# A change to a kernel

A Trainium2 kernel in Tile. Each change is traced through the code before it is run; then its result is given, and at the end why.

## The inputs

From the reference program:

~~~python
D_MODEL = 1024
BATCH = 1
SEQ = 2048
DEPTH = 1
D_MIX = D_MODEL
DN_WIDTH = D_MIX // 2
DN_HEADS = 4
DN_HEAD_DIM = DN_WIDTH // DN_HEADS
CONV_K = 4
DN_CHUNK = 64
SGU_WIDTH = D_MIX - DN_WIDTH
SGU_GROUPS = 4
SGU_GROUP_DIM = SGU_WIDTH // SGU_GROUPS
SGU_CHUNK = 128
IN_COLS = 4 * DN_WIDTH + 2 * DN_HEADS + 2 * SGU_WIDTH
MOE_GROUPS = 8
EXPERTS_PER_GROUP = 8
N_EXPERTS = MOE_GROUPS * EXPERTS_PER_GROUP
TOP_K = 2
D_EXPERT = D_MODEL // 2
MOE_BLOCK = 128
DEEPNORM_ALPHA = (2.0 * DEPTH) ** 0.25
DEEPNORM_BETA = (8.0 * DEPTH) ** -0.25
LN_EPS = 1e-5
RMS_EPS = 1e-6
kernel_name = "hybrid_deltanet_sgu_hmoe_deepnorm"
_first_inputs = setup_inputs
_narrow_inputs = setup_inputs
~~~

The reference program's inputs, by name, type and shape:

~~~text
x: float32 [1, 2048, 1024]
w_in: float32 [1, 1024, 3080]
conv_w: float32 [1, 4, 1536]
a_log: float32 [1, 4]
dt_bias: float32 [1, 4]
dn_norm_w: float32 [1, 128]
sgu_ln_g: float32 [1, 512]
sgu_ln_b: float32 [1, 512]
w_spatial: float32 [1, 4, 128, 128]
b_spatial: float32 [1, 4, 128]
w_out: float32 [1, 1024, 1024]
ln1_g: float32 [1, 1024]
ln1_b: float32 [1, 1024]
w_router_group: float32 [1, 1024, 8]
b_router_group: float32 [1, 8]
w_router_expert: float32 [1, 1024, 64]
b_router_expert: float32 [1, 64]
w_gate: float32 [1, 64, 1024, 512]
w_up: float32 [1, 64, 1024, 512]
w_down: float32 [1, 64, 512, 1024]
ln2_g: float32 [1, 1024]
ln2_b: float32 [1, 1024]
~~~

## The kernel

This version passes the check below. Parts that the changes do not touch are left out, as marked.

~~~python
from contextlib import ExitStack
import numpy as np
import concourse.bass as bass
import concourse.tile as tile
from concourse import mybir
from concourse.masks import make_identity
F32 = mybir.dt.float32
FR = mybir.dt.float32r
BF = mybir.dt.bfloat16
I32 = mybir.dt.int32
U32 = mybir.dt.uint32
AF = mybir.ActivationFunctionType
OP = mybir.AluOpType
AX = mybir.AxisListType
PSUM = bass.MemoryType.PSUM
P = 128
D = 1024
S = 2048
NT = S // P
CH = 512
NCH = S // CH
TPC = CH // P
H = 4
KD = D // P
NE = 64
DE = 512
# ... lines 27 to 29 left out
NF, NPER, PLACES = 4, 5, "ppppBbppmmmmm"
PER = len(PLACES)
PAIR, MID = PLACES.count("p"), PLACES.count("m")
LAST = NPER * (1 + MID)
UNITS = NF + NPER * PER
RING = 12, 14
# ... lines 36 to 38 left out
    at = [z for z in range(PER) if z == 0 or PLACES[z] != PLACES[z - 1]]
# ... lines 40 to 47 left out
def bc(ap, shape):
    return ap.to_broadcast(shape)
# ... lines 50 to 52 left out
class Threads:
# ... lines 54 to 56 left out
    def add(self, gen, prio, delay=0):
        s = [prio, self.t + delay, gen, True]
        self.side.append(s)
# ... lines 60 to 92 left out
class K:
    def __init__(self, tc, ins, out, scr):
        self.tc, self.nc, self.i, self.out, self.scr = tc, tc.nc, ins, out, scr
    def split(self, hi, lo, src, engine=None):
        nc = self.nc
        nc.scalar.activation(hi, src, AF.Copy)
# ... lines 99 to 104 left out
    def consts(self, pool):
        nc = self.nc
        self.ident = pool.tile([P, P], F32, name="ident")
        make_identity(nc, self.ident)
        self.half = pool.tile([P, 16], F32, name="half")
        nc.vector.memset(self.half, -0.5)
    def rpow(self, out, in_, w):
        self.nc.gpsimd.tensor_tensor(out, in_, self.half[:, :w], OP.pow)
    def mixer(self, base, keep, moe_load):
        tc, nc, I = self.tc, self.nc, self.i
        ident = self.ident
        hb = [P, H, P]
        CB = 16
        NB = P // CB
        W = TPC * H
        sh = [P, TPC, H]
# ... lines 121 to 123 left out
        def pool(ctx, name, bufs, side, space=None):
            kw = {"space": space} if space is not None else {}
            return ctx.enter_context(tc.tile_pool(name=name, bufs=bufs, side=side, reuse_waits="tile", **kw))
        fp = pool(right, "m_f", 4, "right")
        tp = pool(right, "m_t", 2, "right")
        sp = pool(right, "m_s", 2, "right")
        psall = ExitStack()
        psb = pool(psall, "m_pb", 4, "left", PSUM)
        psd = pool(psall, "m_pd", 4, "left", PSUM)
        cp = pool(left, "m_c", 1, "left")
        xp = pool(left, "m_x", 4, "left")
        wp = pool(left, "m_w", 2, "left")
        bp = pool(left, "m_b", 2, "left")
# ... lines 137 to 140 left out
        def mask(m):
            return bc(m.unsqueeze(1), hb)
        def rows(v):
            return bc(v.unsqueeze(2), hb)
        class Feed:
# ... lines 146 to 150 left out
            def load(f):
                while f.next_load < len(f.src) and f.next_load < f.next_split + f.depth:
# ... lines 153 to 156 left out
                    f.raw.append(rv)
                    f.next_load += 1
            def split(f):
                ap, n, width, dst = f.src[f.next_split]
                if dst is None:
                    hi = f.wp.tile([P, f.width], FR, tag="hi", bufs=f.parts, name="whi")[:, :n * width].rearrange("p (k n) -> p k n", k=n)
                    lo = f.wp.tile([P, f.width], FR, tag="lo", bufs=f.parts, name="wlo")[:, :n * width].rearrange("p (k n) -> p k n", k=n)
                else:
                    hi, lo = dst()
                f.load()
                self.split(hi, lo, f.raw.pop(0))
                f.out.append((hi, lo))
                f.next_split += 1
                f.load()
            def get(f):
                f.next_get += 1
                while f.next_split < min(f.limit, f.next_get + f.ahead):
                    f.split()
                return f.out.pop(0)
        GV = [(0, 4), (4, 4)]
        ORDER = list(range(16, 20)) + list(range(16))
        PART = [5, 15]
        for j in range(2):
            ORDER.insert(ORDER.index(PART[j]), 20 + j)
        def xtile():
            return (xp.tile([P, 2, CH], FR, tag="xh", name="xh"), xp.tile([P, 2, CH], FR, tag="xl", name="xl"))
        def pieces(c):
            xq = [(I["xT"][c, :, 2 * q:2 * q + 2, :], 2, CH, xtile) for q in range(4)]
            wv = [(I["w_v"][0, :, k:k + n, :], n, 260, None) for k, n in GV]
            pcs = [xq[0], wv[0], xq[1], xq[2], wv[1], xq[3]]
            pcs += [(I["w_v"][1, :, k:k + n, :], n, 260, None) for k, n in GV]
            for m in ORDER:
                pcs.append((I["w_out"][:, 2 * c + m - 20:2 * c + m - 19, :], 1, D, None) if m >= 20 else (I["w_q"][m], KD, P, None))
            return pcs
        def part_out(o, j):
            hi, lo = o.feed.get()
            nc.sync.dma_start(self.scr["w"][0][:, 2 * o.c + j, :], hi[:, 0, :].bitcast(F32))
            nc.sync.dma_start(self.scr["w"][1][:, 2 * o.c + j, :], lo[:, 0, :].bitcast(F32))
        feed = Feed(wp, [p for c in range(NCH) for p in pieces(c)], 3)
        feed.load()
        feed.split()
        feed.split()
        ones = cp.tile([P, P], F32, name="ones")
        nc.vector.memset(ones, 1.0)
        tri = cp.tile([P, P], F32, name="tri")
        nc.gpsimd.affine_select(tri, ones, pattern=[[1, P]], compare_op=OP.is_ge, fill=0.0,
                                base=0, channel_multiplier=-1)
        gts = cp.tile([P, P], F32, name="gts")
        nc.gpsimd.affine_select(gts, ones, pattern=[[-1, P]], compare_op=OP.is_gt, fill=0.0,
                                base=0, channel_multiplier=1)
        convw = cp.tile([P, 12, 4], F32, name="convw")
        nc.sync.dma_start(convw, I["conv_w"])
        alog = cp.tile([P, H], F32, name="alog")
        nc.sync.dma_start(alog, I["a_log"].partition_broadcast(P))
        dtb = cp.tile([P, H], F32, name="dtb")
        nc.sync.dma_start(dtb, I["dt_b"].partition_broadcast(P))
        sgg = cp.tile([P, H], F32, name="sgg")
        nc.sync.dma_start(sgg, I["sgu_g"])
        sgb = cp.tile([P, H], F32, name="sgb")
        nc.sync.dma_start(sgb, I["sgu_b"])
        dnw = cp.tile([P, 1], F32, name="dnw")
        nc.sync.dma_start(dnw, I["dn_w"])
        wsT = cp.tile(hb, F32, name="wsT")
        nc.sync.dma_start(wsT, I["w_sp"])
        cst = cp.tile(hb, F32, name="cst")
        nc.sync.dma_start(cst.rearrange("p g t -> p (g t)"), I["b_sp"].partition_broadcast(P))
        fill = bp.tile([P, CH + 3], I32, tag="pj", name="fill")[:, :CH]
        blk = {P: ones}
# ... lines 225 to 230 stand in the diff
        def setup():
            nc.gpsimd.affine_select(wsT, wsT, pattern=[[0, H], [1, P]], compare_op=OP.is_ge, fill=0.0,
                                    base=0, channel_multiplier=-1)
            nc.gpsimd.memset(fill, SENT)
            nc.vector.memset(carry, 0.0)
            nc.vector.memset(St[0], 0.0)
            nc.vector.memset(hpos, 0.5)
            for b in (16, 32, 64):
                t = cp.tile([P, P], F32, name=f"blk{b}")
                tv = t.rearrange("p (a c) -> p a c", c=b)
                nc.gpsimd.affine_select(tv, ones.rearrange("p (a c) -> p a c", c=b),
                                        pattern=[[-b, P // b], [0, b]], compare_op=OP.is_ge,
                                        fill=0.0, base=0, channel_multiplier=1)
# ... lines 244 to 249 stand in the diff
                nc.vector.tensor_tensor(t, t, gts, OP.mult)
                bm[b] = t
                for z in range(2):
                    hf[b, z] = cp.tile([P, 1], F32, name=f"hf{b}_{z}")
                nc.vector.tensor_reduce(hf[b, 1], t, AX.X, OP.max)
                nc.vector.tensor_scalar(hf[b, 0], hf[b, 1], -1.0, 1.0, op0=OP.mult, op1=OP.add)
            nc.gpsimd.affine_select(id16, bc(ones[:, 0:1].unsqueeze(2), [P, CB, CB]), pattern=[[1, CB], [-1, CB]],
                                    compare_op=OP.is_equal, fill=0.0, base=0, channel_multiplier=0)
            nc.scalar.activation(alog, alog, AF.Exp)
        def setup_cst():
            pr = psd.tile([P, 512], F32, tag="dn", name="prs")
            nc.tensor.matmul(pr, ones, wsT.rearrange("p g t -> p (g t)"), start=True, stop=True)
            for g in range(H):
                nc.vector.scalar_tensor_tensor(cst[:, g, :], pr[:, g * P:(g + 1) * P], sgb[:, g:g + 1], cst[:, g, :],
                                               OP.mult, OP.add)
        prefills = []
        tv = self.scr["tab"].rearrange("(p r) c -> p (r c)", p=P)
        for z in range(2):
            prefills.append((tv[:, z * 2048:(z + 1) * 2048], bc(fill.unsqueeze(1), [P, 4, 512])))
        def four(lhsT, rhs, name):
            p = psd.tile(hb, F32, tag="dn", name=name)
            for h in range(H):
                nc.tensor.matmul(p[:, h, :], lhsT(h), rhs(h), start=True, stop=True)
            return p
        def tfour(src, name):
            p = psd.tile(hb, F32, tag="dn", name=name)
            for h in range(H):
                nc.tensor.transpose(p[:, h, :], src(h), ident)
            return p
        def sumsq(pt, out4):
            sq = tp.tile(hb, F32, tag="ta", bufs=5, name="sq")
            nc.scalar.activation(sq, pt, AF.Square)
            nc.vector.tensor_reduce(out4, sq, AX.X, OP.add)
        class O:
            pass
        def xsl(t, k, s):
            return t[k // 2][:, k % 2, s]
        def xpiece(o, q):
            while len(o.xh) <= q:
                h, l = o.feed.get()
                o.xh.append(h), o.xl.append(l)
        def tokmajor(o, width, fin):
            ps = [psb.tile([P, 512], F32, tag="big", name="pz") for _ in range(TPC)]
            for k in range(KD):
                xpiece(o, k // 2)
                if k % 4 == 0:
                    hi, lo = o.feed.get()
                for t in range(TPC):
                    ts = slice(t * P, (t + 1) * P)
                    self.mm3(ps[t][:, :width], xsl(o.xh, k, ts), xsl(o.xl, k, ts), hi[:, k % 4, :], lo[:, k % 4, :],
                             k == 0, k == KD - 1)
                    yield 3 * width * 0.42
            for t in range(TPC):
                fin(t, ps[t])
        def chmajor(o, m, fin, last=False):
            if m in PART:
                part_out(o, PART.index(m))
            hi, lo = o.feed.get()
            if o.late is not None:
                o.late()
                o.late = None
            ps = psb.tile([P, 512], F32, tag="big", name="pm")
            for k in range(KD):
                self.mm3(ps, hi[:, k, :], lo[:, k, :], xsl(o.xh, k, slice(0, CH)), xsl(o.xl, k, slice(0, CH)),
                         k == 0, k == KD - 1)
                yield 650
                if last and k in (2, 3, 5) and o.feed.next_split < len(o.feed.src):
                    o.feed.split()
            fin(ps)
        def conv(o, m, out):
            def fin(ps):
                pj = bp.tile([P, CH + 3], F32, tag="pj", name="pj")
                nc.gpsimd.tensor_copy(pj[:, :3], carry[:, m, :])
                nc.scalar.activation(pj[:, 3:], ps, AF.Copy)
                nc.scalar.activation(out, ps, AF.Copy, scale=convw[:, m, 3:4])
# ... lines 325 to 335 left out
        def main_a(o, prev, side, done):
            if prev is not None:
                done(prev.vp)
            o.ba = sp.tile([P, TPC, 8], F32, tag="ba", name="ba", bufs=1)
            o.vg = [bp.tile([P, 512], F32, tag="kv", name="vg", bufs=5) for _ in range(TPC)]
# ... lines 341 to 354 left out
            o.uT = bp.tile([P, H, CH], F32, tag="G", name="uT", bufs=1)
# ... lines 356 to 360 left out
        def main_b(o, prev, side, done):
# ... lines 362 to 364 left out
            for h in range(H):
# ... lines 366 to 368 left out
                ks.append(bp.tile([P, CH], F32, tag="kv", name="kT", bufs=5))
# ... lines 370 to 373 left out
            for h in range(H):
# ... lines 375 to 377 left out
                v = bp.tile([P, CH], F32, tag="kv", name="vT", bufs=5)
                vs.append(v)
# ... lines 380 to 382 left out
            o.qT = [fp.tile([P, CH], F32, tag="qT", name="qT") for _ in range(H)]
# ... lines 384 to 389 left out
            o.zT = fp.tile([P, H, CH], F32, tag="zT", name="zT", bufs=1)
# ... lines 391 to 398 left out
        def gate_norm(o):
            o.mv, o.rs = [], []
            for t in range(TPC):
                mv = sp.tile([P, H, 2], F32, tag="mv", bufs=4, name="mv")
                for g in range(H):
                    st = sp.tile([P, 6], F32, tag="st", name="st")
                    nc.vector.bn_stats(st, o.vg[t][:, g * P:(g + 1) * P])
                    nc.vector.bn_aggr(mv[:, g, :], st)
                rs = sp.tile([P, H], F32, tag="rs", bufs=4, name="rs")
                nc.vector.tensor_scalar(rs, mv[:, :, 1], LN_EPS, None, op0=OP.add)
                self.rpow(rs, rs, H)
                o.mv.append(mv), o.rs.append(rs)
                yield 0, 500
            for t in range(TPC):
                for g in range(H):
                    gs = slice(g * P, (g + 1) * P)
# ... lines 415 to 417 left out
        def gating(o):
            for t in range(TPC):
                pm = four(lambda g: o.vg[t][:, g * P:(g + 1) * P], lambda g: wsT[:, g, :], "pmx")
                yt = tp.tile(hb, F32, tag="ta", bufs=5, name="yts")
# ... lines 422 to 425 left out
                nc.sync.dma_start(self.scr["yT"][o.c, :, 4:8, t * P:(t + 1) * P], yt)
        def gates(o):
            ba = o.ba
            g3 = sp.tile(sh, F32, tag="g3", name="g3", bufs=1)
            ab = sp.tile(sh, F32, tag="gab", name="gab", bufs=1)
            mx = sp.tile(sh, F32, tag="gmx", name="gmx", bufs=1)
            be = sp.tile(sh, F32, tag="be", name="be", bufs=1)
            bsq = o.bsq = sp.tile(sh, F32, tag="bsq", name="bsq", bufs=1)
            nc.vector.tensor_tensor(g3, ba[:, :, 4:8], bc(dtb.unsqueeze(1), sh), OP.add)
# ... lines 435 to 440 left out
            nc.vector.scalar_tensor_tensor(g3, ab, -1.0, bc(alog.unsqueeze(1), sh), OP.mult, OP.mult)
# ... lines 442 to 446 left out
            pg = psd.tile([P, 512], F32, tag="dn", name="pg")
            nc.tensor.matmul(pg[:, 0:16], tri, gf, start=True, stop=True)
            nc.tensor.matmul(pg[:, 16:32], gts, gf, start=True, stop=True)
            nc.tensor.matmul(pg[:, 32:48], ones, gf, start=True, stop=True)
            o.eg = sp.tile([P, 3, TPC, H], F32, tag="eg", name="eg")
# ... lines 452 to 454 left out
            for t in range(TPC):
                gm = tp.tile(hb, F32, tag="ta", bufs=5, name="gm")
                nc.vector.tensor_tensor(gm, mask(tri), rows(g3[:, t, :]), OP.mult)
                gms.append(gm)
            yield 500, 6500
            for t in range(TPC):
                yield from scanned(o, t)
                pd = psd.tile([P, 512], F32, tag="dn", name="pd")
                nc.tensor.matmul(pd, gts, gms[t].rearrange("p h i -> p (h i)"), start=True, stop=True)
                d = fp.tile(hb, F32, tag="dec", name="dec")
                nc.scalar.activation(d.rearrange("p h i -> p (h i)"), pd, AF.Exp)
                nc.gpsimd.affine_select(d, d, pattern=[[0, H], [1, P]], compare_op=OP.is_ge, fill=0.0,
                                        base=0, channel_multiplier=-1)
                o.dec.append(d)
                yield 860, 0
        def blocks(d):
            return d.rearrange("w b r s -> (b r) w s")
        def scanned(o, t):
            while o.prev is not None and o.prev.tiles <= t:
                yield 0, 500
        def after(s):
            while s[3]:
                yield 0, 500
        def ktrans(o, ks):
            o.kt = [fp.tile(hb, F32, tag="kt", name="kt") for _ in range(TPC)]
            rk = o.rk = sp.tile(sh, F32, tag="rk", name="rk", bufs=1)
            for t in range(TPC):
                yield from scanned(o, t)
                pt = tfour(lambda h: ks[h][:, t * P:(t + 1) * P], "ptk")
                nc.scalar.activation(o.kt[t], pt, AF.Copy)
                sumsq(pt, rk[:, t, :])
                yield 440, 5000
        def kprep(o):
            o.ktT = []
            G = o.G = bp.tile([P, TPC, H, P], F32, tag="G", name="G", bufs=1)
            Gc = sp.tile([P, W, CB], F32, tag="Gc", name="Gc", bufs=1)
            rk = o.rk
            rkf = rk.rearrange("p t h -> p (t h)")
            nc.vector.tensor_scalar(rkf, rkf, RMS_EPS, None, op0=OP.add)
            self.rpow(rkf, rkf, W)
            yield 0, 4000
            nc.vector.tensor_tensor(rkf, rkf, o.bsq.rearrange("p t h -> p (t h)"), OP.mult)
            for t in range(TPC):
                nc.vector.tensor_tensor(o.kt[t], o.kt[t], rows(rk[:, t, :]), OP.mult)
                if t % 2:
                    yield 0, 1500
            for t in range(TPC):
                p2 = tfour(lambda h: o.kt[t][:, h, :], "p2")
                kT = fp.tile(hb, F32, tag="ktT", name="ktT")
                nc.scalar.activation(kT, p2, AF.Copy)
                o.ktT.append(kT)
                yield 440, 500 if t < 3 else 0
            for t in range(TPC):
                kT = o.ktT[t]
                pk = four(lambda h: kT[:, h, :], lambda h: kT[:, h, :], "pk")
                nc.scalar.activation(G[:, t], pk, AF.Copy)
                gd = tp.tile(hb, F32, tag="ta", bufs=5, name="gd")
                nc.gpsimd.tensor_tensor(gd, G[:, t], mask(blk[CB]), OP.mult)
                nc.vector.tensor_reduce(Gc[:, t * H:(t + 1) * H, :], gd.rearrange("p h (b s) -> p h s b", s=CB), AX.X, OP.add)
                yield 870, 500 if t < 3 else 3000
            nc.sync.dma_start(blocks(self.scr["blk"][0]), Gc)
            yield 0, 3500
            L = sp.tile([P, CB, CB], F32, tag="L", name="L", bufs=1)
            nc.sync.dma_start(L, self.scr["blk"][0].rearrange("w b r s -> (w b) r s"))
            o.L = L
        def merge(o):
            yield 0, 5000
            Tt = sp.tile([P, CB, CB], F32, tag="Tt", name="Tt", bufs=1)
            nc.vector.tensor_copy(Tt, id16)
            pr = sp.tile([P, CB, CB], F32, tag="pr", name="pr", bufs=1)
            for i in range(1, CB):
                nc.vector.tensor_tensor(pr[:, :i, :i], Tt[:, :i, :i], bc(o.L[:, i:i + 1, :i], [P, i, i]), OP.mult)
                nc.vector.tensor_reduce(Tt[:, :i, i], pr[:, :i, :i], AX.X, OP.add, negate=True)
                yield 0, 1000
            Ti = sp.tile([P, CB, CB], F32, tag="L", name="Ti", bufs=1)
            nc.vector.tensor_copy(Ti, Tt.rearrange("p c i -> p i c"))
            XYc = []
            yield 0, 1000
# ... lines 533 to 585 stand in the diff
            for i in range(9 + TPC):
                for t in range(TPC):
                    if 0 <= i - t < 9:
                        pe = next(st[t])
                        yield pe, (0, 500, 0, 0)[t]
        def vprep(o, vs):
            o.vb = []
            for t in range(TPC):
                pt = tfour(lambda h: vs[h][:, t * P:(t + 1) * P], "ptv")
                v = fp.tile(hb, F32, tag="vb", name="vb")
                nc.vector.tensor_tensor(v, pt, rows(o.bsq[:, t, :]), OP.mult)
                o.vb.append(v)
                yield 440, 500
        def qprep(o):
            o.rq = rq = sp.tile([P, TPC, H], F32, tag="rq", name="rq")
            for t in range(TPC):
                pt = tfour(lambda h: o.qT[h][:, t * P:(t + 1) * P], "ptq")
                sumsq(pt, rq[:, t, :])
                yield 440, 500
            rqf = rq.rearrange("p t h -> p (t h)")
            nc.vector.tensor_scalar(rqf, rqf, RMS_EPS, float(P), op0=OP.add, op1=OP.mult)
            self.rpow(rqf, rqf, W)
            o.rq2 = sp.tile([P, TPC, H], F32, tag="rq2", name="rq2")
            nc.vector.tensor_tensor(o.rq2, rq, rq, OP.mult)
        def attn(o):
            o.at = []
            for t in range(TPC):
                tsl = slice(t * P, (t + 1) * P)
                pa = four(lambda h: o.ktT[t][:, h, :], lambda h: o.qT[h][:, tsl], "pa")
                nc.vector.tensor_tensor(o.dec[t], pa, o.dec[t], OP.mult)
                o.at.append(o.dec[t])
                yield 870, 0
        def scan(o):
            o.outs = []
            def out(t, y, ro):
                nc.vector.tensor_tensor(ro, ro, o.rq[:, t, :], OP.mult)
                nc.vector.tensor_tensor(y, y, rows(ro), OP.mult)
                yield 0, 8000
                py = tfour(lambda h: y[:, h, :], "pyt")
                yt = tp.tile(hb, F32, tag="ta", bufs=5, name="ytd")
                nc.vector.tensor_tensor(yt, py, o.zT[:, :, t * P:(t + 1) * P], OP.mult)
                yield 440, 5000
                nc.sync.dma_start(self.scr["yT"][o.c, :, 0:4, t * P:(t + 1) * P], yt)
            for t in range(TPC):
                tsl = slice(t * P, (t + 1) * P)
                S0, S1 = St[t % 2], St[(t + 1) % 2]
                pp = four(lambda h: o.ktT[t][:, h, :], lambda h: S0[:, h, :], "pp")
                R = tp.tile(hb, F32, tag="R", bufs=1, name="R")
                nc.vector.tensor_tensor(R, pp, rows(o.eg[:, 0, t, :]), OP.mult)
                nc.vector.tensor_tensor(R, o.vb[t], R, OP.subtract)
                po = four(lambda h: o.qT[h][:, tsl], lambda h: S0[:, h, :], "po")
                nc.gpsimd.tensor_tensor(o.kt[t], o.kt[t], rows(o.eg[:, 1, t, :]), OP.mult)
                yield 1740, 1500
                y = tp.tile(hb, F32, tag="o", name="o")
                nc.vector.tensor_tensor(y, po, rows(o.eg[:, 0, t, :]), OP.mult)
                pv = four(lambda h: o.T[t][:, h, :], lambda h: R[:, h, :], "pv")
                V = tp.tile(hb, F32, tag="V", bufs=1, name="V")
                nc.scalar.activation(V, pv, AF.Copy)
                yield 870, 3500
                pS = four(lambda h: o.kt[t][:, h, :], lambda h: V[:, h, :], "pS")
                for h in range(H):
                    nc.vector.scalar_tensor_tensor(S1[:, h, :], S0[:, h, :], o.eg[:, 2, t, h:h + 1], pS[:, h, :],
                                                   OP.mult, OP.add)
                p4 = four(lambda h: o.at[t][:, h, :], lambda h: V[:, h, :], "p4")
                o.tiles = t + 1
                nc.vector.tensor_tensor(y, y, p4, OP.add)
                ro = sp.tile([P, H], F32, tag="ro", name="ro")
# ... lines 653 to 656 left out
                o.outs.append(run.add(out(t, y, ro), 1, 5500))
# ... lines 658 to 673 left out
        cp2 = pool(base, "o_c", 1, "left")
        yp = pool(base, "o_y", 4, "left")
        wp2 = pool(base, "o_w", 2, "left")
        bp2 = pool(base, "o_b", 2, "left")
        sp2 = pool(base, "o_s", 1, "left")
# ... lines 679 to 689 left out
        nc.gpsimd.iota(io64, pattern=[[1, NE]], base=0, channel_multiplier=0, allow_small_or_imprecise_dtypes=True)
        rec = cp2.tile([P, NT, 2, 4], I32, name="rec")
        nc.gpsimd.iota(rec[:, :, :, 0], pattern=[[P, NT], [0, 2]], base=0, channel_multiplier=1)
        nc.gpsimd.iota(rec[:, :, :, 2], pattern=[[2 * P, NT], [1, 2]], base=0, channel_multiplier=2)
# ... lines 694 to 698 left out
        nc.gpsimd.affine_select(lts, onesb, pattern=[[1, P]], compare_op=OP.is_gt, fill=0.0,
                                base=0, channel_multiplier=-1)
# ... lines 701 to 710 left out
        for c, t0, nt in units:
            kp = 1024 // (nt * P)
            pcs += [(self.scr["yT"][c, :, k:k + kp, t0 * P:(t0 + nt) * P], kp, nt * P, ytile(kp, nt * P)) for k in range(0, KD, kp)]
        feed = Feed(wp2, pcs, 0, ahead=0, width=1024)
        wq, kept = [], {}
        def wload():
# ... lines 717 to 720 left out
            for j in range(2):
                nc.sync.dma_start(q[j].bitcast(F32), self.scr["w"][j][:, k:k + 2, z * 512:(z + 1) * 512])
            if u == KEPT:
                kept[z, k] = q
            wq.append(q)
# ... lines 726 to 733 left out
        loads = [lambda i=i, k=k: keep["ring"][i].append(self.load1(i, k)) for i, k in list(in_use(NF))[:NR]]
        def main_c(o, side):
# ... lines 736 to 739 left out
            def residual(t):
                rows_of.append((o, t))
# ... lines 742 to 745 left out
                o.xr.append(bp2.tile([P, D], F32, tag="xr", bufs=NXR, name="xr"))
                nc.sync.dma_start(o.xr[t], I["x"][tt * P:(tt + 1) * P, :])
            for z in range(2):
                ps = [psb.tile([P, 512], F32, tag="big", name="po2") for _ in range(nt)]
                for k in range(KD):
                    if z == 0 and k % kp == 0:
                        yy.append(feed.get())
# ... lines 753 to 769 left out
                zz = slice(z * 512, (z + 1) * 512)
# ... lines 771 to 773 left out
            bc = side(logits(o), 2, 13000)
            o.rt = side(chain(after(bc), *([after(o.before.rt)] if o.before is not None else []), route(o)), 3)
        def norm(o):
# ... lines 777 to 784 left out
            if o.last:
                for t, xr in enumerate(o.xr):
# ... lines 787 to 802 left out
        def logits(o):
            c, t0, nt = o.unit
            t0 += c * TPC
            o.pl = psd.tile([P, TPC, 72], F32, tag="dn", name="pl")
            for t, xr in enumerate(o.xr):
# ... lines 808 to 810 left out
                for z in range(2):
                    pt = tfour(lambda k: xr[:, (4 * z + k) * P:(4 * z + k + 1) * P], "pt")
                    nc.scalar.activation(hT[:, 4 * z:4 * z + 4, :], pt, AF.Copy)
                yield 880, 2500
                (nc.scalar if o.last else nc.sync).dma_start(self.scr["h"][(t0 + t) * P:(t0 + t + 1) * P, :], xr)
# ... lines 816 to 819 left out
        def route(o):
            c, t0, nt = o.unit
            lg = sp2.tile([P, TPC, 72], F32, tag="lg", name="lg")[:, :nt]
            nc.vector.tensor_tensor(lg, o.pl[:, :nt], bc(br.unsqueeze(1), [P, nt, 72]), OP.add)
            yield from self.route(c * TPC + t0, lg, sp2, psd, io64, rec, onesb, lts, eacc, scat)
        prev.sc = run.add(chain(attn(prev), scan(prev)), 0)
        before = None
# ... lines 827 to 831 left out
        for u, unit in enumerate(units):
# ... lines 833 to 850 left out
        self.plan(keep, cp2, psd, plan, onesb, eacc)
        psall.close()
    def plan_consts(self, keep, cp):
        nc = self.nc
        per = [P, NPER, PER]
        c = {}
        def iota(name, shape, pattern, base, mult, sl=None, dt=F32):
            if name not in c:
                c[name] = cp.tile(shape, dt, name="p" + name)
            nc.gpsimd.iota(c[name] if sl is None else c[name][:, :, sl], pattern=pattern, base=base,
                           channel_multiplier=mult, allow_small_or_imprecise_dtypes=True)
        for a, b in places():
            kind, nth = PLACES[a], PLACES[:a].count(PLACES[a])
            if kind in "pm":
                n, first = (PAIR, LAST) if kind == "p" else (MID, NPER)
                iota("rank", per, [[n, NPER], [1, b - a]], first + nth, 0, slice(a, b))
            else:
                iota("rank", per, [[1, NPER], [0, 1]], 0, 0, slice(a, b))
        iota("base", per, [[0, NPER], [0, PER]], 0, NE)
        z = PLACES.index("b")
        iota("base", per, [[0, NPER], [0, 1]], P * NE, NE, slice(z, z + 1))
        nc.gpsimd.iota(keep["rows"][:, :NF], pattern=[[1, NF]], base=0, channel_multiplier=NE)
# ... lines 873 to 878 left out
    def plan(self, keep, cp, psd, c, onesb, eacc):
        nc = self.nc
        LB = UNITS - NF
        pc = psd.tile([P, NE], F32, tag="dn", name="pc")
        nc.tensor.matmul(pc, onesb, eacc, start=True, stop=True)
        pcc = psd.tile([NE, 1], F32, tag="dn", name="pcc")
# ... lines 885 to 888 left out
        more = cp.tile([NE, NE], BF, name="more")
        nc.vector.tensor_scalar(more, key[:NE], kc, None, op0=OP.is_lt)
        prc = psd.tile([NE, 1], F32, tag="dn", name="prc")
        nc.tensor.matmul(prc, more, onesb[:NE, 0:1], start=True, stop=True)
        prr = psd.tile([P, NE], F32, tag="dn", name="prr")
# ... lines 894 to 898 left out
        pp = psd.tile([P, LB], F32, tag="dn", name="pperm")
# ... lines 900 to 902 left out
        nc.vector.tensor_tensor(rows, pp.rearrange("p (a b) -> p a b", b=PER), c["base"], OP.add)
# ... lines 904 to 909 left out
        nc.vector.tensor_scalar(t, prr, float(NPER), float(P), op0=OP.is_lt, op1=OP.mult)
        nc.vector.tensor_scalar(cap, prr, float(LAST), -float(h), op0=OP.is_ge, op1=OP.mult)
        nc.vector.tensor_tensor(cap, cap, t, OP.add)
        nc.vector.memset(cap[:, :NF], 0.0)
        nc.vector.tensor_scalar(cap, cap, float(P), None, op0=OP.add)
# ... lines 915 to 919 left out
        nc.vector.tensor_reduce(n, ov, AX.X, OP.add)
        nc.vector.tensor_copy(keep["n"], n)
    def route(self, t0, lg, sp, psd, io64, rec, onesb, lts, eacc, scat):
        tc, nc = self.tc, self.nc
        T = lg.shape[1]
        def s3(n, tag, dt=F32):
            return sp.tile([P, TPC, n], dt, tag=tag, name=tag)[:, :T]
        gm, gi = s3(8, "gm"), s3(8, "gi", U32)
        for t in range(T):
# ... lines 929 to 934 left out
        nc.vector.tensor_tensor(oh, bc(io64[:, 0:8].unsqueeze(1), [P, T, 8]), bc(gf, [P, T, 8]), OP.is_equal)
        ex = s3(8, "ex")
        nc.vector.tensor_tensor(ex, lg[:, :, 0:8], bc(gm[:, :, 0:1], [P, T, 8]), OP.subtract)
# ... lines 938 to 940 left out
        for t in range(T):
            nc.vector.tensor_tensor(wm[:, t, :].rearrange("p (g e) -> p g e", g=8),
                                    lg[:, t, 8:72].rearrange("p (g e) -> p g e", g=8),
                                    bc(oh[:, t, :].unsqueeze(2), [P, 8, 8]), OP.mult)
        yield 0, 0
        wi = s3(8, "wi")
        nc.vector.tensor_reduce(wi, wm.rearrange("p t (g e) -> p t e g", g=8), AX.X, OP.add)
        em, ei = s3(8, "em"), s3(8, "ei", U32)
        for t in range(T):
# ... lines 950 to 954 left out
        nc.vector.scalar_tensor_tensor(ee, bc(gf, [P, T, 2]), 8.0, ee, OP.mult, OP.add)
# ... lines 956 to 959 left out
        E = sp.tile([P, TPC, 2, NE], F32, tag="E", name="E")[:, :T]
        EB = s3(64, "EB", BF)
        for t in range(T):
            nc.vector.tensor_tensor(E[:, t], bc(io64.unsqueeze(1), [P, 2, NE]), bc(ee[:, t, :].unsqueeze(2), [P, 2, NE]), OP.is_equal)
        nc.vector.tensor_tensor(EB, E[:, :, 0, :], E[:, :, 1, :], OP.add)
        yield 0, 5500
        pp = psd.tile([P, T, NE], F32, tag="dn", name="pp2")
        for t in range(T):
# ... lines 968 to 972 left out
        nc.vector.tensor_reduce(pg, ex, AX.X, OP.add)
# ... lines 974 to 976 left out
        w2 = rec[:, t0:t0 + T, :, 1].bitcast(F32)
# ... lines 978 to 984 left out
        for t in range(T):
            nc.vector.tensor_tensor(E[:, t], E[:, t], bc(pp[:, t, :].unsqueeze(1), [P, 2, NE]), OP.mult)
        nc.vector.tensor_reduce(po, E, AX.X, OP.add)
        yield 0, 3000
        row = sp.tile([P, TPC, 2], I32, tag="row", bufs=6, name="row")[:, :T]
        rowv = s3(2, "rowv", I32)
        nc.vector.scalar_tensor_tensor(rowv, po, float(NE), ee, OP.mult, OP.add)
        for t in range(T):
            nc.vector.tensor_tensor(eacc, eacc, EB[:, t, :], OP.add)
        yield 0, 3000
        for t in range(T):
            for j in range(2):
                nc.gpsimd.tensor_copy(row[:, t, j:j + 1], rowv[:, t, j:j + 1])
                ins = nc.gpsimd.indirect_dma_start(
                    out=self.scr["tab"], out_offset=bass.IndirectOffsetOnAxis(ap=row[:, t, j:j + 1].bitcast(U32), axis=0),
# ... lines 1000 to 1003 left out
                scat.append(ins)
    def phase3(self, ctx, keep, gb):
        tc, nc, I = self.tc, self.nc, self.i
# ... lines 1007 to 1010 left out
        cp = ctx.enter_context(tc.tile_pool(name="p3c", bufs=1))
        wp = ctx.enter_context(tc.tile_pool(name="p3w", bufs=LEAD + 1))
        tp = ctx.enter_context(tc.tile_pool(name="p3t", bufs=2))
# ... lines 1014 to 1016 left out
        ident = self.ident
# ... lines 1018 to 1025 left out
        def table(i, rows):
            nc.gpsimd.indirect_dma_start(out=tix[:, i, :], out_offset=None, in_=self.scr["tab"], in_offset=ioff(rows),
                                         bounds_check=S * NE - 1, oob_is_err=False)
        def further():
# ... lines 1030 to 1041 left out
            nc.gpsimd.iota(li, pattern=[[1, NL + 1]], base=0, channel_multiplier=0, allow_small_or_imprecise_dtypes=True)
            io = cp.tile([P, NE], F32, name="io")
            nc.gpsimd.iota(io, pattern=[[1, NE]], base=0, channel_multiplier=0, allow_small_or_imprecise_dtypes=True)
            for z in range(0, NL + 1, 8):
                n = min(8, NL + 1 - z)
                zz = slice(z, z + n)
                t = tp.tile([P, 512], F32, tag="lt", name="lt", bufs=1).rearrange("p (l e) -> p l e", e=NE)[:, :n]
                full = [P, n, NE]
                nc.vector.tensor_tensor(t, bc(src.unsqueeze(1), full), bc(li[:, zz].unsqueeze(2), full), OP.is_le)
                nc.vector.tensor_reduce(el[:, zz], t, AX.X, OP.add)
                nc.vector.tensor_tensor(t, t, bc(ov.unsqueeze(1), full), OP.mult)
                nc.vector.tensor_reduce(bl[:, zz], t, AX.X, OP.add)
                nc.vector.tensor_tensor(t, bc(io.unsqueeze(1), full), bc(el[:, zz].unsqueeze(2), full), OP.is_equal)
                nc.vector.tensor_tensor(t, t, bc(keep["cap"].unsqueeze(1), full), OP.mult)
                nc.vector.tensor_reduce(bb[:, zz], t, AX.X, OP.add)
# ... lines 1057 to 1059 left out
            nc.gpsimd.iota(pt64, pattern=[[0, 1]], base=0, channel_multiplier=NE, allow_small_or_imprecise_dtypes=True)
            nc.vector.scalar_tensor_tensor(bl, bl, float(NE), bc(pt64, [P, NL + 1]), OP.mult, OP.add)
            wrow = cp.tile([P, 12], F32, name="wrow")
            nc.gpsimd.iota(wrow, pattern=[[1, 12]], base=0, channel_multiplier=12, allow_small_or_imprecise_dtypes=True)
            nc.vector.tensor_tensor(bl, bl, el, OP.add)
            nc.vector.tensor_scalar(li, el, float(NE), float(S * NE), op0=OP.is_ge, op1=OP.mult)
            nc.vector.tensor_tensor(lists[0][:, :, 12], bl, li, OP.add)
            nc.vector.scalar_tensor_tensor(lists[0][:, :, :12], bc(el.unsqueeze(2), [P, NL + 1, 12]), float(P * 12),
                                           bc(wrow.unsqueeze(1), [P, NL + 1, 12]), OP.mult, OP.add)
# ... lines 1069 to 1086 left out
        def run(lo, hi, ring):
            blocks, todo = [], []
            for i in range(lo, hi):
# ... lines 1090 to 1094 left out
                g.two = j == "p"
                g.units = [i, i + 1] if g.two else [i]
                g.again = j == "b"
                g.keeps = j == "B"
                g.idx = tix[:, i, :]
                g.ws = blocks[-1].ws if g.again else [list(ring.get(u, ())) for u in g.units]
                g.x = XG[len(blocks) % NX]
                g.n = len(blocks)
                blocks.append(g)
            queue = []
            for n, k in in_use(len(blocks)):
                g = blocks[n]
                if not g.two:
                    queue.append((g, k))
                if not g.again and k >= len(g.ws[0]):
                    todo += [(g, s, k) for s in range(len(g.units))]
            def loads():
                while todo and self.room() is not None:
                    g, s, k = todo.pop(0)
                    g.ws[s].append(load1(g.units[s], k))
# ... lines 1115 to 1118 left out
            def ahead(n=LEAD):
                while queue and len(waiting) < n and len(queue[0][0].ws[0]) > queue[0][1]:
# ... lines 1121 to 1123 left out
                    waiting.append((hi_, lo_))
# ... lines 1125 to 1131 left out
            def after(g, n):
                n += g.n
                return blocks[n] if n < len(blocks) else None
# ... lines 1135 to 1138 left out
            def rows(g):
                if g is not None:
                    nc.gpsimd.indirect_dma_start(out=g.x, out_offset=None, in_=self.scr["h"],
                                                 in_offset=ioff(g.idx[:, 0:1]), bounds_check=S - 1, oob_is_err=False)
            def transp(g):
                if g is None:
                    return
                if g.two:
                    g.xT = tp.tile([P, KD, P], F32, tag="xh", name="exT")
                else:
                    g.xh = tp.tile([P, KD, P], FR, tag="xh", name="exh")
                    g.xl = tp.tile([P, KD, P], FR, tag="xl", name="exl")
                for z in range(2):
                    pt = ps_t.tile([P, 4, P], F32, tag="tr", name="ept")
                    for k in range(4):
                        nc.tensor.transpose(pt[:, k, :], g.x[:, (4 * z + k) * P:(4 * z + k + 1) * P], ident)
                    zs = slice(4 * z, 4 * z + 4)
                    if g.two:
                        nc.scalar.activation(g.xT[:, zs, :], pt, AF.Copy)
                    else:
                        self.split(g.xh[:, zs, :], g.xl[:, zs, :], pt)
            def residual(g):
                if g is not None:
                    g.f = tp.tile([P, D], F32, tag="f", name="f", bufs=3)
                    nc.scalar.activation(g.f, g.x, AF.Identity, scale=g.idx[:, 3:4].bitcast(F32))
            H2 = P // 2
            two = [slice(0, H2), slice(H2, P)]
            def gate_up(g, k):
# ... lines 1167 to 1169 left out
                if g.two:
                    for z, ps in enumerate((g.pg, g.pu)):
                        for s, r in enumerate(two):
# ... lines 1173 to 1180 left out
            def hidden(g):
                g.sg = tp.tile([P, DE], F32, tag="sg", name="sg")
                nc.scalar.activation(g.sg, g.pg, AF.Silu)
                nc.vector.tensor_tensor(g.sg, g.sg, g.pu, OP.mult)
            def hidden_t(g):
# ... lines 1186 to 1188 left out
                for k in range(4):
                    nc.tensor.transpose(pt[:, k, :], g.sg[:, k * P:(k + 1) * P], ident)
                if g.two:
                    g.hT = tp.tile([P, 4, P], F32, tag="hT0", name="hTw")
                    nc.scalar.activation(g.hT, pt, AF.Copy)
                else:
                    g.hT = [tp.tile([P, 4, P], FR, tag=f"hT{z}", name=f"hT{z}") for z in range(2)]
                    self.split(*g.hT, pt)
                g.pd = [ps_d.tile([P, 512], F32, tag="dn", name="epd") for _ in range(2)]
            def down(g, k):
                if g is None:
                    return
                halves = [(g.pd[z], slice(z * 512, (z + 1) * 512)) for z in range(2)]
                if g.two:
                    for pd, zz in halves:
                        for s, r in enumerate(two):
# ... lines 1205 to 1214 left out
            def weigh(g):
                if g is None:
                    return
                for z in range(2):
                    zz = slice(z * 512, (z + 1) * 512)
                    nc.vector.scalar_tensor_tensor(g.f[:, zz], g.pd[z], g.idx[:, 1:2].bitcast(F32), g.f[:, zz], OP.mult, OP.add)
                ins = nc.gpsimd.indirect_dma_start(out=self.scr["y"], out_offset=ioff(g.idx[:, 2:3]), in_=g.f,
# ... lines 1222 to 1225 left out
                scatters.append(ins)
            loads()
            for n in range(4):
                slots(after(blocks[0], n))
                if n < 2:
                    rows(after(blocks[0], n))
            transp(blocks[0])
            ahead()
            for n in range(len(blocks) + 2):
                g, before, behind, nxt = (blocks[j] if 0 <= j < len(blocks) else None for j in (n, n - 1, n - 2, n + 1))
# ... lines 1236 to 1259 left out
        reg = nc.alloc_registers("blocks")
# ... lines 1261 to 1276 left out
    def norm2(self, ctx, g2, b2):
        tc, nc, I = self.tc, self.nc, self.i
        yp = ctx.enter_context(tc.tile_pool(name="p4y", bufs=NT))
        sp = ctx.enter_context(tc.tile_pool(name="p4s", bufs=4))
        y = self.scr["y"].rearrange("(t j) d -> t j d", j=2)
# ... lines 1282 to 1288 left out
        def stats(t, f):
# ... lines 1290 to 1292 left out
            st, rs = sp.tile([P, 2, 6], F32, tag="st", name="st4"), sp.tile([P, 2], F32, tag="rs", name="rs4")
            for z in range(2):
                nc.vector.bn_stats(st[:, z, :], o[:, z * 512:(z + 1) * 512])
            mv = sp.tile([P, 2], F32, tag="mv", name="mv4")
# ... lines 1297 to 1313 left out
        with tc.manual_schedule():
            todo = [load(t) for t in range(NT)]
            work = []
            for t in range(NT + 2):
                if t < NT:
                    work.append(stats(t, todo[t]))
# ... lines 1320 to 1325 left out
    def run(self):
        tc = self.tc
        with ExitStack() as ctx:
            cp = ctx.enter_context(tc.tile_pool(name="base", bufs=1, side="left"))
# ... lines 1330 to 1335 left out
            with ExitStack() as base:
                with tc.manual_schedule():
                    self.mixer(base, keep, lambda: self.ring(ring))
# ... lines 1339 to 1345 left out
    def ring(self, ctx):
        n = len(self.rp)
        self.rp.append(ctx.enter_context(self.tc.tile_pool(name=f"p3r{n}", bufs=RING[n], side="right", reuse_waits="tile")))
    def room(self):
        for n, h in enumerate(self.held):
            if len(h) < RING[n] or h[0] in self.freed:
                return n
    def piece(self):
# ... lines 1354 to 1358 left out
        h.append(t.name)
# ... lines 1360 to 1364 left out
def layout(inputs):
# ... lines 1366 to 1369 left out
    o["xT"] = x.T.reshape(KD, P, NCH, CH).transpose(2, 1, 0, 3)
# ... lines 1371 to 1379 left out
    o["sgu_g"], o["sgu_b"] = (a[n][0].reshape(H, P).T for n in ("sgu_ln_g", "sgu_ln_b"))
# ... lines 1381 to 1387 left out
    dn = a["w_down"][0].reshape(NE, DE // P, P, D)
    o["w_e"] = np.concatenate([gu, dn], 1).transpose(0, 2, 1, 3)
# ... lines 1390 to 1392 left out
def kernel(**inputs):
# ... lines 1394 to 1399 left out
    with tile.TileContext(nc) as tc:
        scr = {"yT": tc.dram_tile([NCH, P, KD, CH], F32, name="scr_yT"),
               "h": tc.dram_tile([S, D], F32, name="scr_h"),
               "y": tc.dram_tile([2 * S, D], F32, name="scr_y"),
               "blk": [tc.dram_tile([TPC * H, 8, 16, 16], F32, name=f"scr_blk{z}") for z in range(3)],
               "w": [tc.dram_tile([P, KD, D], F32, name=f"scr_w{z}") for z in range(2)],
               "tab": tc.dram_tile([S * NE, 4], I32, name="scr_tab")}
        K(tc, ins, out, scr).run()
    r = _run(nc, [{"in_" + k: v for k, v in arrays.items()}], core_ids=[0])
    return r.results[0]["out_0"].reshape(1, S, D)
~~~

## The check

Each version is built for the chip and then run in the instruction-level simulator with its race detector on. The run must end, and the outputs must be finite and agree with the reference within bounds. A version can fail by a data race, a semaphore race, a deadlock, NaN or inf, wrong values, a read of memory that it has not written, or a refusal by the build. The simulator fills memory that was never written with NaN and refuses most reads of bytes that still belong to an earlier tile. Tile gives a tile its slot at its first write; tiles of one tag take their slots in the order in which the code first writes them, while other ready work may be reordered; a deadlock over slots is found when the kernel is built. The race detector takes semaphore waits and drains, with what follows from them, as order. Queue order serves between TensorE's matmuls and transposes, except in the row-tile case below; on another engine it does not order a compute instruction's write after an earlier compute instruction's read, whatever the distance. It also counts as data races, when nothing orders them, two engines on one PSUM bank and 32-partition quadrant, reads included; two matmuls from different row tiles of one tiling mode into one bank and quadrant; and two Pool instructions in which different Q7 cores both read or both write the same 16 partitions, the cores being counted from each operand's start partition. A wait on an engine's compute instruction covers its earlier compute instructions. Most reads of SBUF or PSUM bytes last written under another tensor's name are refused, padding included.

## Change 1, to the kernel above

~~~diff
--- before.py
+++ after.py
@@ -225,6 +225,8 @@
         hf = {}
         bm = {}
         id16 = cp.tile([P, CB, CB], F32, name="id16")
+        blkF = cp.tile([P, P], F32, name="blkF")
+        Qs = [cp.tile([P, H // 2, 2, P // 2], F32, name=f"Q{z}") for z in range(TPC)]
         hpos = cp.tile([P, 16], F32, name="hpos")
         carry = cp.tile([P, 12, 3], F32, name="carry")
         St = [sp.tile(hb, F32, name=f"S{z}", bufs=1) for z in range(2)]
@@ -244,6 +246,17 @@
                 nc.gpsimd.affine_select(tv, tv, pattern=[[b, P // b], [0, b]], compare_op=OP.is_ge,
                                         fill=0.0, base=b - 1, channel_multiplier=-1)
                 blk[b] = t
+            for q in Qs:
+                nc.vector.memset(q, 0.0)
+            nc.vector.memset(blkF, 0.0)
+            for z in range(2):
+                m = tp.tile([P, NB // 2, CB], F32, tag="ta", bufs=5, name="bf")
+                nc.gpsimd.affine_select(m, bc(ones[:, 0:1].unsqueeze(2), [P, NB // 2, CB]), pattern=[[-CB, NB // 2], [0, CB]],
+                                        compare_op=OP.is_ge, fill=0.0, base=-z * P // 2, channel_multiplier=1)
+                nc.gpsimd.affine_select(m, m, pattern=[[CB, NB // 2], [0, CB]], compare_op=OP.is_ge, fill=0.0,
+                                        base=z * P // 2 + CB - 1, channel_multiplier=-1)
+                tv = blkF.rearrange("p (n two s) -> p n two s", two=2, s=CB)[:, :, 0, :]
+                nc.vector.tensor_tensor(tv, tv, m, OP.add)
             for b in (16, 32, 64):
                 t = cp.tile([P, P], F32, name=f"bm{b}")
                 nc.vector.tensor_tensor(t, blk[2 * b], blk[b], OP.subtract)
@@ -533,53 +546,65 @@
             for z, src in enumerate((Tt, Ti)):
                 nc.sync.dma_start(self.scr["blk"][1 + z].rearrange("w b r s -> (w b) r s"), src)
             yield 0, 3500
-            for z in range(2):
-                d = sp.tile([P, W, CB], F32, tag=("Gc", "pr")[z], name=f"xy{z}", bufs=1)
-                nc.sync.dma_start(d, blocks(self.scr["blk"][1 + z]))
-                XYc.append(d)
-            yield 0, 4000
+            Xc = sp.tile([P, W, CB], F32, tag="Gc", name="xc", bufs=1)
+            nc.sync.dma_start(Xc, blocks(self.scr["blk"][1]))
+            Yc = sp.tile([P, W // 2, CB], F32, tag="pr", name="yc", bufs=1)
+            v = self.scr["blk"][2].rearrange("(v hp) (e two) r s -> hp two e r v s", hp=2, two=2)
+            for hp in range(2):
+                for e in range(NB // 2):
+                    r = hp * P // 2 + e * CB
+                    nc.sync.dma_start(Yc[r:r + CB], v[hp, 0, e])
+            yield 0, 7500
             o.T = []
-            def expand(m, c, b):
-                nc.vector.tensor_tensor(m.rearrange("p h (n s) -> p h n s", s=b), bc(c.unsqueeze(2), [P, H, P // b, b]),
-                                        bc(blk[b].rearrange("p (n s) -> p n s", s=b).unsqueeze(1), [P, H, P // b, b]), OP.mult)
+            H2, HP = H // 2, P // 2
+            half = [slice(z * HP, (z + 1) * HP) for z in range(2)]
+            def first(m, b):
+                return m.rearrange("p h (n two s) -> p h n two s", two=2, s=b)[:, :, :, 0, :]
             def bmask(t, b):
-                B = bp.tile(hb, F32, tag="B", name="B", bufs=3)
-                nc.gpsimd.tensor_tensor(B, o.G[:, t], mask(bm[b]), OP.mult)
+                B = bp.tile([P, H, HP], F32, tag="B", name="B", bufs=3)
+                nc.gpsimd.tensor_tensor(B.rearrange("p h (n s) -> p h n s", s=b), first(o.G[:, t], b),
+                                        bc(first(bm[b].unsqueeze(1), b), [P, H, HP // b, b]), OP.mult)
                 return B
-            def narrow(lhsT, rhs, b, name):
-                p = psd.tile([P, 512], F32, tag="dn", name=name)[:, :H * b].rearrange("p (h s) -> p h s", s=b)
-                for h in range(H):
-                    nc.tensor.matmul(p[:, h, :], lhsT[:, h, :], rhs[:, h, :], start=True, stop=True)
-                return p
             def steps(t):
-                X, Yc = (c[:, t * H:(t + 1) * H, :] for c in XYc)
+                X = Xc[:, t * H:(t + 1) * H, :]
                 B = bmask(t, CB)
-                Y = bp.tile(hb, F32, tag="Y", name="Y", bufs=TPC)
-                expand(Y, Yc, CB)
+                Y = bp.tile([P, H2, P], F32, tag="Y", name="Y", bufs=TPC)
+                sh = [P, H2, NB, CB]
+                nc.vector.tensor_tensor(Y.rearrange("p h (n s) -> p h n s", s=CB), bc(Yc[:, t * H2:(t + 1) * H2, :].unsqueeze(2), sh),
+                                        bc(blkF.rearrange("p (n s) -> p n s", s=CB).unsqueeze(1), sh), OP.mult)
                 yield 0
                 for b in (16, 32, 64):
-                    p1 = narrow(B, X, b, "pq")
-                    Q = bp.tile([P, H, P // 2], F32, tag="Q", name="Q")[:, :, :b]
-                    nc.scalar.activation(Q, p1, AF.Copy)
+                    p1 = psd.tile([P, 512], F32, tag="dn", name="pq")[:, :H2 * b].rearrange("p (h s) -> p h s", s=b)
+                    for h in range(H):
+                        nc.tensor.matmul(p1[half[h % 2], h // 2, :], B[:, h, :], X[:, h, :], start=True, stop=True)
+                    Q = Qs[t][:, :, :, :b]
+                    for z, r in enumerate(half):
+                        nc.scalar.activation(Q[r, :, z, :], p1[r], AF.Copy)
                     yield 250
-                    p2 = narrow(Y, Q, b, "pxq")
+                    p2 = psd.tile([P, 512], F32, tag="dn", name="pxq")[:, :H * b].rearrange("p (h s) -> p h s", s=b)
+                    for h in range(0, H, 2):
+                        nc.tensor.matmul(p2[:, h:h + 2, :], Y[:, h // 2, :], Q[:, h // 2], start=True, stop=True)
                     if b < 64:
                         B = bmask(t, 2 * b)
                         N = bp.tile([P, H, 2 * b], F32, tag=f"X{2 * b}", name="X", bufs=TPC)
                     else:
+                        o.T.append(fp.tile(hb, F32, tag="T", name="T"))
                         N = o.T[t]
                     nc.vector.tensor_scalar(N[:, :, :b], X, hf[b, 0], None, op0=OP.mult)
                     nc.vector.scalar_tensor_tensor(N[:, :, b:], X, hf[b, 1], p2, OP.mult, OP.subtract)
                     X = N
-                    if b == 16:
-                        o.T.append(fp.tile(hb, F32, tag="T", name="T"))
                     if b < 64:
-                        expand(o.T[t], X, 2 * b)
+                        Tf = bp.tile([P, H, HP], F32, tag="Tf", name="Tf", bufs=3)
+                        sh = [P, H, HP // (2 * b), 2 * b]
+                        nc.vector.tensor_tensor(Tf.rearrange("p h (n s) -> p h n s", s=2 * b), bc(X.unsqueeze(2), sh),
+                                                bc(first(blk[2 * b].unsqueeze(1), 2 * b), sh), OP.mult)
                     else:
                         nc.gpsimd.tensor_tensor(o.T[t], o.T[t], o.dec[t], OP.mult)
                     yield 250
                     if b < 64:
-                        p3 = tfour(lambda h: o.T[t][:, h, :], "py")
+                        p3 = psd.tile([P, 512], F32, tag="dn", name="py")[:, :H2 * P].rearrange("p (h s) -> p h s", s=P)
+                        for h in range(H):
+                            nc.tensor.matmul(p3[half[h % 2], h // 2, :], Tf[:, h, :], ident, start=True, stop=True)
                         nc.scalar.activation(Y, p3, AF.Copy)
                         yield 440
             st = [steps(t) for t in range(TPC)]
~~~

### Trace

1. The diff, hunk by hunk.
- Hunk 1: new `cp` tiles `blkF` [128,128] and four `Qs` [128,2,2,64], fp32.
- Hunk 2: memsets of `Qs` and `blkF`; two `m` tiles [128,4,16] under tag "ta"; sums into `blkF`.
- Hunk 3a: `Xc` (tag "Gc") as before; `Yc` [128,8,16] (tag "pr") filled by 8 DMAs from `scr["blk"][2]`.
- Hunk 3b: `B` [128,4,64], `Y` [128,2,128]; `p1`, `p3` (tag "dn") reshaped; `Q` moves to `Qs[t]`; tag "Q" goes; new tag "Tf" (bufs 3); the `T` tile is taken at b=64; transposes become matmuls against `ident`.

2. SBUF. Added per partition: `blkF` 512 B, `Qs` 4×1024, "Tf" 3×1024, 7680 B in all. Removed: "B" 3×1024, "Y" 4×1024, "Q" 2×1024, 9216 B. The left side shrinks by 1536 B.

3. `blkF`. For z, `m` keeps p − 64z − 16n ≥ 0 and 64z + 15 + 16n − p ≥ 0, so n = (p mod 64)//16 within half z. `tv` is the `two`=0 view, columns 32n..32n+15. So blkF[p, 32n+s] = 1 for n = (p mod 64)//16; odd 16-column blocks stay 0 from the memset. Both inputs of the add start at partition 0. The two selects on `m` use the same partitions per core.

4. `Yc`. `scr["blk"][2]` is [w,b,r,s] = Ti of block b, w = 4t+h. With w = 2v+hp and b = 2e, `Yc[64hp+16e+r, v, s]` = Ti_w block 2e [r,s]. hp=0,e=0 writes partitions 0–15; hp=1,e=3 writes 112–127; eight DMAs cover all 128 partitions and v 0..7. `Yc[:, 2t:2t+2]` gives w = 4t+2h'+hp, head 2h'+hp of tile t. The slot of "pr" is released after the last reduce in the `Tt` loop, which precedes these DMAs in program order.

5. What the passing code computes. bm[b][p,c] = 1 where p lies in the second half and c in the first half of a 2b-block; hf[b,1] marks second-half rows. p1[c,s] = Σ_p B[p,c]X[p,s] is nonzero only for c in first halves. Y[p,c] = Ti_blk[p mod 16, c mod 16], so p2[c,s] = Σ_p Y[p,c]Q[p,s] draws only on rows p in first halves. Only first-half rows of Y and first-half columns of B matter.

6. New `B` and `p1`. `first(G, b)` has n = 128/(2b) = 64/b: 4, 2, 1 for b = 16, 32, 64, matching `HP // b`. Compact column c' = nb+s stands for column 2bn+s. Each operand has three free dims. `p1[half[h % 2], h // 2, :]`: K=128, M=64, output at partition 0 or 64, N=b. Heads 0 and 2 write quadrants 0–1 in columns 0..b−1 and b..2b−1; heads 1 and 3 write quadrants 2–3. Does a second `start=True` spoil the first? The Trainium skill, "PSUM — Partial Sum Buffer", states that first_mm clears bits and not data; nothing accumulates, so both results stand. These are column tiles with operands from partition 0, one row tile, so queue order between the matmuls suffices.

7. `Q` and `p2`. `Q[r, :, z, :]` gets `p1[r]`, shape [64,2,b], start partition 0 or 64 on both sides. The bytes at partitions 64–127 with z=0, and 0–63 with z=1, are written only by `nc.vector.memset(q, 0.0)` under the same name, and never again. `Q[:, h // 2]` is [128,2,b]; output `p2[:, h:h+2, :]` is 2b ≤ 128 contiguous columns. p2[c, h+z, s] = Σ over p in half z of Y[p,h',c]·Q[p,h',z,s]. At b=16, Y[64z+16e+r, h', 32e+s] = Ti block 2e [r,s] for head 2h'+z, from steps 3 and 4; Q row 16e+r stands for column 32e+r. This equals the old sum. Odd column blocks give 0, as the old zero rows of Q did. Y is finite everywhere, so the zero halves add 0 and no NaN.

8. `Tf` and `p3`. After b=16, B2 = 32: `sh` = [128,4,2,32]; `first(blk[32], 32)` has n = 2, columns 64n+s. Tf[p,h,32n+s] = X[p,h,s] where p lies in 32-block 2n, the first-half columns of the old expanded T. The matmul with `ident` gives p3[c',c] = Tf[c,c'], the transposed rows needed, in half h%2, column group h//2. The next `B` at b=32 uses compact index 32n+s for column 64n+s: the same map. After b=32: n = 1, c' = s for columns 0..63, matching b=64. `p3` is [128,2,128], fully written by four matmuls, and `Y` has that shape. `p1` and `p3` are read only by ScalarE, `p2` only by VectorE, so no bank has two readers.

9. Rewrites. `Q` at b=32 overwrites columns the b=16 `p2` matmul read, and `Y` is rewritten after `p2` read it; Tile draws these waits from the access history, as for any tile. The `Qs[t]` rewrite in the next chunk is the same write-after-read on one named tile. `sh` is rebound inside `steps` only, a local name.

10. Slots. Step j of tile t runs at i = t+j; nine steps: j0; j1–3 (b=16), j4–6 (b=32), j7–8 (b=64).
- "Tf": written j2 and j5, read j3 and j6. i=2 Tf(0); i=3 read, then Tf(1); i=4 read, Tf(2); i=5 Tf'(0), read Tf(2), Tf(3): three live at the moment of none beyond Tf'(0), Tf(2), then Tf'(0), Tf(3). i=6 read Tf'(0), Tf'(1), read Tf(3). At most two live against three slots.
- "B": writes at j0, j2, j5, reads j1, j4, j7, as before. At i=5: B''(0) is written with B'(1), B'(2) live, three; B'(1) is read, then B'(3) makes three again. It fits.
- "dn": p1 is evacuated in its own step, p2 likewise, p3 likewise.
- "T": first write moves later, to j8, in order t=0..3, so `o.T[t]` indexes the right tile; it waits on the previous scan's `pv`, which the earlier placement needed sooner.
- "Gc": `Xc` takes the slot after the DMA out of `Gc`.
- "ta" in setup: each `m` is read before the next is written.

11. Removed waits. The expand into `o.T[t]` and the `tfour` reads go. `o.T[t]` is now written whole at j8, columns :64 and 64:, before the GpSimd multiply by `o.dec[t]`. The place where `setup()` is called is left out; it also builds `blk` and `bm`, which the same steps read.

12. Weighing. The index maps of steps 6–8 agree with the old algebra, slots suffice, and PSUM accesses keep one reader per bank. The riskiest new access is the `p2` read of the never-rewritten halves of `Qs[t]`, closed by `nc.vector.memset(q, 0.0)`. A smaller risk is a builder refusal of the fp32 matmuls with output at partition 64 or the strided rhs `Q[:, h // 2]`; nothing printed shows such a rule. The version should pass.

Verdict before the run: it passes the check (chance of passing: 80 in 100).

### Result

The version passed the check. It also gave the right result on a Trainium2 chip.

## Why change 1 passed

A near version failed with a data race:

~~~text
PsumBankConflict: PSUM bank conflict (core 0): PE WRITE(pxq_1643) and the earlier PE WRITE(pxq_1643) both use PSUM bank 6, partitions 0-31, and nothing orders them: the earlier instruction is PE instruction #769 and engine PE is only synchronized with PE instructions through #765. PSUM collision: two Tensor Engine matmuls from different row tiles (stationary operands at SBUF partitions 0 and 64, tiling mode 64x128) write the same PSUM bank quadrant (partitions 0-127 and 0-127) without ordering. The PE array runs different row tiles of one tiling mode concurrently; on trn2 this is NRT error 1004 (PSUM_COLLISION) at 4 or more fp32 columns per matmul and silently wrong sums at 1-2 columns.
[cut]
~~~

From that version to this one:

~~~diff
--- before.py
+++ after.py
@@ -227,4 +227,5 @@
         id16 = cp.tile([P, CB, CB], F32, name="id16")
         blkF = cp.tile([P, P], F32, name="blkF")
+        Qs = [cp.tile([P, H // 2, 2, P // 2], F32, name=f"Q{z}") for z in range(TPC)]
         hpos = cp.tile([P, 16], F32, name="hpos")
         carry = cp.tile([P, 12, 3], F32, name="carry")
@@ -246,12 +247,15 @@
                                         fill=0.0, base=b - 1, channel_multiplier=-1)
                 blk[b] = t
+            for q in Qs:
+                nc.vector.memset(q, 0.0)
             nc.vector.memset(blkF, 0.0)
             for z in range(2):
-                r = slice(z * P // 2, (z + 1) * P // 2)
-                tv = blkF[r].rearrange("p (n two s) -> p n two s", two=2, s=CB)[:, :, 0, :]
-                nc.gpsimd.affine_select(tv, bc(ones[r, 0:1].unsqueeze(2), [P // 2, NB // 2, CB]),
-                                        pattern=[[-CB, NB // 2], [0, CB]], compare_op=OP.is_ge, fill=0.0, base=0, channel_multiplier=1)
-                nc.gpsimd.affine_select(tv, tv, pattern=[[CB, NB // 2], [0, CB]], compare_op=OP.is_ge, fill=0.0,
-                                        base=CB - 1, channel_multiplier=-1)
+                m = tp.tile([P, NB // 2, CB], F32, tag="ta", bufs=5, name="bf")
+                nc.gpsimd.affine_select(m, bc(ones[:, 0:1].unsqueeze(2), [P, NB // 2, CB]), pattern=[[-CB, NB // 2], [0, CB]],
+                                        compare_op=OP.is_ge, fill=0.0, base=-z * P // 2, channel_multiplier=1)
+                nc.gpsimd.affine_select(m, m, pattern=[[CB, NB // 2], [0, CB]], compare_op=OP.is_ge, fill=0.0,
+                                        base=z * P // 2 + CB - 1, channel_multiplier=-1)
+                tv = blkF.rearrange("p (n two s) -> p n two s", two=2, s=CB)[:, :, 0, :]
+                nc.vector.tensor_tensor(tv, tv, m, OP.add)
             for b in (16, 32, 64):
                 t = cp.tile([P, P], F32, name=f"bm{b}")
@@ -574,10 +578,11 @@
                     for h in range(H):
                         nc.tensor.matmul(p1[half[h % 2], h // 2, :], B[:, h, :], X[:, h, :], start=True, stop=True)
-                    Q = bp.tile([P, H2, P // 2], F32, tag="Q", name="Q")[:, :, :b]
-                    nc.scalar.activation(Q, p1, AF.Copy)
+                    Q = Qs[t][:, :, :, :b]
+                    for z, r in enumerate(half):
+                        nc.scalar.activation(Q[r, :, z, :], p1[r], AF.Copy)
                     yield 250
                     p2 = psd.tile([P, 512], F32, tag="dn", name="pxq")[:, :H * b].rearrange("p (h s) -> p h s", s=b)
-                    for h in range(H):
-                        nc.tensor.matmul(p2[:, h, :], Y[half[h % 2], h // 2, :], Q[half[h % 2], h // 2, :], start=True, stop=True)
+                    for h in range(0, H, 2):
+                        nc.tensor.matmul(p2[:, h:h + 2, :], Y[:, h // 2, :], Q[:, h // 2], start=True, stop=True)
                     if b < 64:
                         B = bmask(t, 2 * b)
~~~

The exposed place is the second matmul of each merge level. Heads are packed in pairs, even heads on partitions 0–63 and odd heads on 64–127. The near version fed each head from its own half, `Y[half[h % 2], h // 2, :]` and `Q[half[h % 2], h // 2, :]`, into one `p2` tile. The message names that pair: two writes of `pxq` into bank 6, stationary operands at partitions 0 and 64, tiling mode 64x128. The rule stands in the message and in the Trainium skill, "PSUM — Partial Sum Buffer": different row tiles may not use one bank at once, and queue order does not separate them; on trn2 this is error 1004 at four or more fp32 columns per matmul, and these matmuls write at least 16.

This version issues `nc.tensor.matmul(p2[:, h:h + 2, :], Y[:, h // 2, :], Q[:, h // 2], start=True, stop=True)`. Both operands start at partition 0 and span 128 partitions, so there is one row tile and queue order suffices. The heads stay apart because `Q[r, :, z, :]` is written only in half z, while the other half keeps the zeros of `nc.vector.memset(q, 0.0)`. The `p1` matmuls also write at partitions 0 and 64, in both versions, but those are column tiles on disjoint quadrants with operands from partition 0.

The trace in hindsight. The forecast was right. Step 7 decided it: the full-height `p2` contraction and the zero halves of `Qs[t]`. The row-tile test was made in step 6 for `p1` but never stated for `p2`, where the near version broke. One count is wrong: step 10 stops counting "B" at i=5 and says it fits in three. At i=6 B''(1) is written, in program order, while B''(0), B'(2) and B'(3) are still unread, which makes four tiles against three slots. That order of writes and reads of "B" is the same in the kernel before the change, and the build found no deadlock over slots in either. The other steps hold. Step 11 rested on the left-out call of `setup()`; step 10's "T" wait rested partly on left-out thread order; step 12's "nothing printed shows such a rule" leaned on an absence. The pass settles the refusal doubt on fp32 outputs at partition 64 and on the strided `Q[:, h // 2]`, and the chip run confirms the values.

To carry over. When a change packs operands into partition halves, check the start partition of each matmul's SBUF operands: slices from 0 and 64 are different row tiles and, in one tiling mode, must not write one PSUM bank and quadrant unordered. A 128-partition contraction avoids the collision; it keeps the heads apart here because the unused half of the moving operand is zeroed under its own name.
